# A change to a kernel

A Trainium2 kernel in raw Bass for eight cores. Each change is traced through the code before it is run; then its result is given, and at the end why.

## The inputs

From the reference program:

~~~python
D_MODEL = 2048
BATCH = 8
SEQ = 2048
DEPTH = 1
DEC_BATCH = 16
DEC_SEQ = 2048
PAST_LEN = 128
D_MIX = 2048
ATTN_HEADS = 8
ATTN_KV_HEADS = 2
ATTN_HEAD_DIM = 128
ATTN_WIDTH = ATTN_HEADS * ATTN_HEAD_DIM
KV_WIDTH = ATTN_KV_HEADS * ATTN_HEAD_DIM
MLSTM_HEADS = 4
MLSTM_QK_DIM = 128
MLSTM_V_DIM = 256
MLSTM_QK_WIDTH = MLSTM_HEADS * MLSTM_QK_DIM
MLSTM_WIDTH = MLSTM_HEADS * MLSTM_V_DIM
N_GATE_COLS = 4 * MLSTM_HEADS
GRID_W = 64
ROPE_THETA = 10000.0
Q_BLOCK = 128
CHUNK = 128
EPS = 1e-6
IN_SPLITS = (ATTN_WIDTH, KV_WIDTH, KV_WIDTH, ATTN_WIDTH,
             MLSTM_QK_WIDTH, MLSTM_QK_WIDTH, MLSTM_WIDTH, MLSTM_WIDTH, MLSTM_WIDTH,
             N_GATE_COLS)
D_IN_PROJ = ATTN_WIDTH + 2 * KV_WIDTH + ATTN_WIDTH + 2 * MLSTM_QK_WIDTH + 3 * MLSTM_WIDTH + N_GATE_COLS
kernel_name = "hymba_attn_mlstm_bidir_encoder"
def setup_inputs(seed: int = 0) -> dict:
    key = jax.random.key(seed)
    ks = jax.random.split(key, 9)
    x_prompt = jax.random.normal(ks[0], (BATCH, SEQ, D_MODEL), jnp.float32)
    x_sample = jax.random.normal(ks[1], (DEC_BATCH, DEC_SEQ, D_MODEL), jnp.float32)
    norm_g = 1.0 + 0.02 * jax.random.normal(ks[2], (DEPTH, D_MODEL), jnp.float32)
    w_in = jax.random.normal(ks[3], (DEPTH, D_MODEL, D_IN_PROJ), jnp.float32) * (D_MODEL ** -0.5)
    fb = jnp.linspace(3.0, 6.0, MLSTM_HEADS, dtype=jnp.float32)
    zb = jnp.zeros((MLSTM_HEADS,), jnp.float32)
    gate_base = jnp.concatenate([zb, fb, zb, fb])
    b_gates = gate_base[None, :] + 0.1 * jax.random.normal(ks[4], (DEPTH, N_GATE_COLS), jnp.float32)
    q_norm_g = 1.0 + 0.02 * jax.random.normal(ks[5], (DEPTH, ATTN_HEAD_DIM), jnp.float32)
    k_norm_g = 1.0 + 0.02 * jax.random.normal(ks[6], (DEPTH, ATTN_HEAD_DIM), jnp.float32)
    mlstm_norm_g = 1.0 + 0.02 * jax.random.normal(ks[7], (DEPTH, MLSTM_WIDTH), jnp.float32)
    w_out = jax.random.normal(ks[8], (DEPTH, D_MIX, D_MODEL), jnp.float32) * (D_MIX ** -0.5)
    return {"x_prompt": x_prompt, "x_sample": x_sample, "norm_g": norm_g, "w_in": w_in,
            "b_gates": b_gates, "q_norm_g": q_norm_g, "k_norm_g": k_norm_g,
            "mlstm_norm_g": mlstm_norm_g, "w_out": w_out}
~~~

## The kernel

This version passes the check below. Parts that the changes do not touch are left out, as marked.

~~~python
import numpy as np
from contextlib import ExitStack
import ml_dtypes
import concourse.bass as bass
import concourse.mybir as mybir
from concourse.bass_utils import run_bass_kernel_spmd
F32 = mybir.dt.float32
BF16 = mybir.dt.bfloat16
ALU = mybir.AluOpType
AF = mybir.ActivationFunctionType
AX = mybir.AxisListType
D = 2048
SEQ = 2048
NT = SEQ // 128
KC = D // 128
# ... lines 16 to 68 left out
def build_program(nseq=SEQ_PER_CORE):
    nc = bass.Bass("TRN2", target_bir_lowering=False)
    def din(name, shape, dt=F32):
        return nc.dram_tensor(name, shape, dt, kind="ExternalInput").ap()
# ... lines 73 to 86 left out
    xnd = nc.dram_tensor("xnd", [SEQ, D], BF16, kind="Internal").ap()
    with ExitStack() as es:
        pe, act, dve, pool, sp = nc.tensor, nc.scalar, nc.vector, nc.gpsimd, nc.sync
        def sb(name, shape, dt):
            return es.enter_context(nc.sbuf_tensor(name, shape, dt))
        def sem(name):
            return es.enter_context(nc.semaphore(name))
        hT = sb("hT", [128, NT, KC, 128], BF16)
        mixT = sb("mixT", [128, KC, SEQ], BF16)
# ... lines 96 to 99 left out
        gcol = sb("gcol", [128, KC], F32)
# ... lines 101 to 109 left out
        PP = [es.enter_context(nc.psum_tensor("PP%d" % i, [128, 1024], F32)) for i in range(4)]
        identb = cb[:, 0:128]
# ... lines 112 to 115 left out
        def bankb(i):
            return PP[i // 2].bitcast(BF16)[:, 1024 * (i % 2):1024 * (i % 2) + 1024]
        def csl(c):
            return slice(c * 128, (c + 1) * 128)
        mixflat = mixT[:, :, :].rearrange("p k t -> p (k t)")
        arflat = arena[:, :]
        def carve(region, off, shape, dt):
            n = int(np.prod(shape[1:]))
            nb = n * (4 if dt == F32 else 2)
            base, size = (arflat, ARENA) if region == 'ar' else (mixflat, 65536)
            assert off % 4 == 0 and off + nb <= size, (region, off, nb)
            v = base[:, off // 2:(off + nb) // 2]
            if dt == F32:
                v = v.bitcast(F32)
            if len(shape) == 3:
                v = v.rearrange("p (a b) -> p a b", a=shape[1])
            return v
        xin = [carve('ar', 8192 * i, [128, D], F32) for i in range(3)] + [carve('mx', 8192 * i, [128, D], F32) for i in range(2)]
        xn0 = [carve('ar', 24576 + 4096 * i, [128, D], BF16) for i in range(2)] + [carve('mx', 16384, [128, D], BF16)]
        PA = PP[2].bitcast(BF16).rearrange("p (k e) -> p k e", k=KC)
        xf = [carve('mx', 49152 + 8192 * i, [128, D], F32) for i in range(2)]
        xnm = [carve('ar', 23552 + 4096 * i, [128, D], BF16) for i in range(2)]
        qT = [carve('mx', 32768 + 8192 * i, [128, 2, SEQ], BF16) for i in range(2)]
        kT = [carve('mx', 49152 + 4096 * i, [128, SEQ], BF16) for i in range(2)]
# ... lines 140 to 145 left out
        obf = [carve('ar', o, [128, 4, 128], BF16) for o in (28672, 29696, 22528, 23552)]
        acc = [bank(4).rearrange("p (q e) -> p q e", q=2), bank(5).rearrange("p (q e) -> p q e", q=2)]
        xg = [carve('ar', 32768 + 1536 * i, [128, 3, 128], F32) for i in range(2)]
        t1 = [carve('ar', 35840 + 1536 * i, [128, 3, 128], F32) for i in range(2)]
        t2 = [carve('mx', 24576 + 1536 * i, [128, 3, 128], F32) for i in range(2)]
        tab = [carve('ar', 38912 + 1024 * i, [128, 2, 128], F32) for i in range(2)]
        qr = [carve('mx', 29696 + 768 * i, [128, 3, 128], BF16) for i in range(4)]
# ... lines 153 to 165 left out
        kxb = [carve('ar', 19968 + 256 * i, [128, 128], BF16) for i in range(4)]
        Pm = [[carve('ar', 20992 + 512 * i + 256 * d, [128, 128], BF16) for d in range(2)] for i in range(2)]
        Csf = [carve('ar', 22016 + 768 * i, [128, 257], BF16) for i in range(2)]
        ob = [carve('ar', 23552 + 512 * i, [128, 256], BF16) for i in range(2)]
        soz = [carve('ar', 24576 + 2048 * i, [128, 512], F32) for i in range(2)]
# ... lines 171 to 177 stand in the diff
        w_first = [sem("w_first%d" % i) for i in range(4)]
# ... lines 179 to 198 stand in the diff
            return 64 * s + 16 * p + T + 1
        def vz(s, p, T):
            return 64 * s + 16 * p + T + 1
        def vt(s, t):
# ... lines 203 to 212 stand in the diff
            return 64 * s + 16 * h + c + 1
        def vu(s, h, c):
            return 60 * s + 15 * h + c + 1
# ... lines 216 to 249 left out
        def nheads(p):
            return 3 if p % 2 == 0 else 2
# ... lines 252 to 267 left out
        def unit_bank(s, p, u):
            return 6 if p == 3 and u < 8 else 6 + u % 2
        def lead_mark(k):
            return 16 * 4 * (4, 9)[k] // 12
        def weight(s, p, u):
            kind, pw, T = units(s, p)[u]
# ... lines 274 to 292 left out
        quotas = {(s_, p_): quota_table(s_, p_) for s_ in range(nseq) for p_ in range(4)}
        ready = {}
        for s_ in range(nseq):
            for p_ in range(4):
# ... lines 297 to 302 stand in the diff
            return zp[T] if early(s, p, T) else zb[T % 8]
        def where(t):
            p, r = divmod(t, 64)
            n, j = divmod(r, 8)
            return p, n % 2, n // 2, j
        def block_of(t):
            return t // 8 - 1 if t % 8 == 0 and t >= 8 else None
        G1, G2, G3, GT = 205, 209, 213, 192
        def pre(s, h, tb, place):
            if s + 1 >= nseq or h == 3:
                return None
# ... lines 314 to 333 stand in the diff
                ncol = 512 if nh == 3 else 256
                W = wslot(qname(p), s)
# ... lines 336 to 345 stand in the diff
                for kc in range(KC):
                    if s + p + T == 0 and kc % 4 == 0:
                        pe.wait_ge(w_first[kc // 4], 16)
                    m = pe.matmul(bank(b)[:, 0:ncol], hT[:, T, kc, :], W[:, kc, 0:ncol], start=(kc == 0), stop=(kc == KC - 1))
                    if kc == KC - 1:
                        m.then_inc(p_q, 1)
                    yield
            def z_unit(s, p, T, b, half=0):
                W = wslot('Z%d' % p, s)
                if T == 0:
                    pe.wait_ge(weights_in('Z%d' % p, s), vw('Z%d' % p, s))
                for kc in range(KC):
                    m = pe.matmul(bank(b)[:, 256 * half:256 * half + 256], hT[:, T, kc, :], W[:, kc, :],
                                  start=(kc == 0), stop=(kc == KC - 1))
# ... lines 360 to 384 stand in the diff
                                pe.wait_ge(d_z, vz(0, 0, 1 + i))
                            for _ in z_unit(0, 0, T - 7 + i, 6 + i // 2, i % 2):
                                pass
                            ring[6 + i // 2] = ('Z', 0, T - 7 + i)
            def filler(s, p):
                for u, (kind, pw, T) in enumerate(units(s, p)):
# ... lines 391 to 402 stand in the diff
                    else:
                        yield from z_unit(s, pw, T, b)
            def scores(s, t):
                p, hh, qb, j = where(t)
# ... lines 407 to 416 stand in the diff
                m.then_inc(p_sc, 1)
            def values(s, t):
                p, hh, qb, j = where(t)
# ... lines 420 to 422 left out
                for k in range(2):
# ... lines 424 to 428 left out
                    for u in range(2):
                        for e in range(2):
                            qi = 2 * k + e
                            m = pe.matmul(acc[k][:, e, 0:129], PT[t % NPT][:, 512 * u + 128 * qi:512 * u + 128 * qi + 128],
                                          vx[p // 2][:, 2 * j + u, :], start=(j == 0 and u == 0 and e == 0), stop=(j == 7 and u == 1 and e == 1))
                    if k == 0 and j == 7:
                        m.then_inc(p_pa, 1)
                m.then_inc(p_pv, 1)
            def gate_products(s, t):
                pg = bank(7)
                if 2 <= t - GT < 10:
                    i = t - GT - 2
# ... lines 441 to 451 stand in the diff
                                          start=(kc == 0), stop=(kc == KC - 1), tile_position=(0, 32 * j))
                    if i == 7:
                        m.then_inc(p_g, 1)
                elif t == G1:
                    pe.wait_ge(d_g, vg(s, 1))
# ... lines 457 to 470 left out
            def attention(s):
                fil, done = None, 0
                for t in range(258):
                    p, j = t // 64, t % 64
                    if t == 0:
                        fil, done = filler(s, 0), 16 * lead(s, 0)
                        for i in range(done):
# ... lines 478 to 484 stand in the diff
                    if t + 1 < 256:
                        scores(s, t + 1)
                    while t < 256 and done < quotas[s, p][j]:
                        next(fil)
# ... lines 489 to 494 stand in the diff
                    elif t >= 2 and t % 8 != 2:
                        values(s, t - 2)
            def state_b(s, h, c):
                if c < NT - 1:
                    pe.wait_ge(d_ub, vst(s, h, c + 1))
# ... lines 500 to 517 left out
            def states(s, h):
                W = wslot('QKV%d' % h, s)
                pe.wait_ge(weights_in('QKV%d' % h, s), vw('QKV%d' % h, s))
                for tb in (3, 2, 1, 0):
                    for which in range(2):
                        b = 1 - which
                        if tb < 3:
                            if which == 0:
                                pe.wait_ge(a_mq, 16 * s + 4 * h + 3 - tb)
                            else:
                                pe.wait_ge(d_mk, 16 * s + 4 * h + 3 - tb)
                        elif h == 0:
                            pe.wait_ge(a_ex, vt(s, 255))
                        else:
                            pe.wait_ge(d_h, vh(s, h - 1, 14))
# ... lines 533 to 538 stand in the diff
                        i = 15 - c
                        if c == 0:
                            pe.wait_ge(a_v, vh(s, h, 13))
# ... lines 542 to 547 stand in the diff
                            pe.wait_ge(d_z, vz(s, 3, 15))
                            pe.wait_ge(d_g, vg(s, 14))
                        else:
                            pe.wait_ge(d_h, vh(s, h - 1, 15))
                            pe.wait_ge(d_sz, vh(s, h - 1, 14 + i if i < 2 else 15))
# ... lines 553 to 618 left out
            def project(s):
                for k in range(64):
                    nb, T = divmod(k, NT)
                    W = wslot('OUT%d' % nb, s)
# ... lines 623 to 630 stand in the diff
                        pe.wait_ge(d_y, 64 * s + k - 3)
                    else:
                        pe.wait_ge(d_h, vh(s, 3, 15))
                    for kc in range(KC):
                        m = pe.matmul(bank(k % 4), mixT[:, kc, csl(T)], W[:, kc, :], start=(kc == 0), stop=(kc == KC - 1))
# ... lines 636 to 641 stand in the diff
                attention(s)
# ... lines 643 to 646 left out
        def scalar_program():
            def x_square(s, T, src, junk):
                b = T % 2
                if s == 0:
                    act.wait_ge(ld_x[T % 5], 16 * (T // 5 + 1))
                    if T >= 3:
                        act.wait_ge(p_xt, 2 * (T - 2))
                else:
                    act.wait_ge(ld_xf[1 - b], 16 * (8 * (s - 1) + T // 2 + 1))
# ... lines 656 to 666 stand in the diff
            def x_scale(s, T, src, dst):
# ... lines 668 to 671 left out
            def q_square(s, p, T, b):
                nh = nheads(p)
                pv = bank(b)
                c_ss = 8 + 4 * (T % 2)
# ... lines 676 to 689 stand in the diff
                    a = act.copy(vx[p // 2][:, T, 0:128], pv[:, 384:512])
                a.then_inc(a_qs, 1)
            def z_tanh(s, p, T, b):
                act.wait_ge(p_z, vz(s, p, T))
                if T >= 8 and not early(s, p, T - 8):
                    act.wait_ge(d_n5, vb(s, 8 * p + 2 * (T // 4) - 3))
# ... lines 696 to 800 left out
            def outputs(s, h):
# ... lines 802 to 808 stand in the diff
                        act.wait_ge(d_so, vh(s, h, c - 1))
                        if c >= 3:
                            act.wait_ge(p_ot, vh(s, h, c - 3))
                        act.activation(ob[i], soz[i][:, 0:256], AF.Square, accum_out=st[:, 64 + i:65 + i]).then_inc(a_os, 1)
# ... lines 813 to 838 left out
        def vector_program():
            def x_var(s, T):
# ... lines 841 to 844 left out
                dve.tensor_scalar(st[:, 2 + b:3 + b], st[:, b:b + 1], 1.0 / D, EPS, ALU.mult, ALU.add).then_inc(d_rl, 1)
            def x_scale(s, T, src, dst):
                b = T % 2
# ... lines 848 to 857 stand in the diff
                nh, r = nheads(p), T % 2
                dve.wait_ge(p_q, vq(s, p, T))
                if vq(s, p, T) > 2:
                    dve.wait_ge(g_t2, vq(s, p, T) - 2)
                    dve.wait_ge(d_t1, vq(s, p, T) - 2)
                dve.tensor_tensor(xg[r][:, 0:nh, :], bank(b)[:, 0:nh * 128].rearrange("p (h e) -> p h e", h=nh), gqk[:, 0:nh, :],
                                  ALU.mult).then_inc(d_xg, 1)
            def q_cos(s, p, T):
                nh, r = nheads(p), T % 2
# ... lines 867 to 872 left out
            def q_sum(s, p, T):
                nh, r = nheads(p), T % 2
                dve.wait_ge(a_qs, vq(s, p, T))
                if vq(s, p, T) > 2:
                    dve.wait_ge(g_rq, vq(s, p, T) - 2)
                dve.tensor_scalar(st[:, 24 + 4 * r:24 + 4 * r + nh], st[:, 8 + 4 * r:8 + 4 * r + nh], 1.0 / 128, EPS,
                                  ALU.mult, ALU.add).then_inc(d_rq, 1)
# ... lines 880 to 890 stand in the diff
            def early_gate(T):
                dve.wait_ge(a_th, vz(0, 0, T + 1))
                dve.scalar_tensor_tensor(zpair[T // 2], zpair[T // 2], 1.0, bank(6 + T // 2 % 2), ALU.add, ALU.mult).then_inc(d_z, 2)
            def first_pass(s):
                if s == 0:
                    x_var(0, 0)
# ... lines 897 to 909 stand in the diff
                        x_var(0, T + 3)
                    if s == 0 and T in (8, 12):
                        for i in range(2):
# ... lines 913 to 927 stand in the diff
                        dve.reciprocal(den[0], acc[0][:, :, 128:129].rearrange("p q e -> p (q e)")).then_inc(d_r4, 1)
                        dve.wait_ge(d_r4, vb(s, b))
                    else:
                        dve.wait_ge(p_pv, vt(s, 8 * b + 7))
                        dve.reciprocal(den[1], acc[1][:, :, 128:129].rearrange("p q e -> p (q e)")).then_inc(d_r5, 1)
# ... lines 933 to 940 left out
            def gate_steps(s, t):
# ... lines 942 to 1000 left out
                elif t == GT + 31:
                    dve.wait_ge(a_g, 5 * s + 4)
                    dve.tensor_tensor(eXl[:, :, :], eX[:, :, :], lam[:, :, :], ALU.mult).then_inc(d_g, 1)
                    dve.tensor_tensor(tA, bb, Mx, ALU.add).then_inc(d_g, 1)
            def attention(s):
                for t in range(-1, 258):
                    if t == -1:
                        for u, (kind, pw, T) in enumerate(units(s, 0)[:lead(s, 0)]):
# ... lines 1009 to 1015 stand in the diff
                                q_sum(s, pw, T)
                            else:
                                z_gate(s, pw, T, b)
                        continue
                    for p, T, b in at(s, t - 2, 'A'):
                        if t - 2 >= 0:
                            q_sum(s, p, T)
                    for p, T, b in at(s, t - 1, 'A'):
                        if t - 1 >= 0:
                            q_cos(s, p, T)
                    for p, T, b in at(s, t, 'A'):
# ... lines 1027 to 1032 stand in the diff
            def state_b(s, h, c):
                pd = bank(5)[:, 0:257]
# ... lines 1035 to 1041 stand in the diff
                else:
                    dve.wait_ge(g_csb, vst(s, h, c + 1))
                    dve.wait_ge(d_ub, vst(s, h, c + 1))
                    dve.scalar_tensor_tensor(Ub, Ub, lam[:, c, 4 + h:5 + h], pd, ALU.mult, ALU.add).then_inc(d_ub, 1)
# ... lines 1046 to 1049 left out
            def pre_var(s, h, tb, place):
                T = pre(s, h, tb, place)
                if T is not None:
                    x_var(s + 1, T)
            def pre_scale(s, h, tb, place):
                T = pre(s, h, tb, place)
# ... lines 1056 to 1061 stand in the diff
                    for c in range(4 * tb + 3, 4 * tb - 1, -1):
                        i = 15 - c
# ... lines 1064 to 1066 left out
                        tp = bankb(4)[:, 0:128]
# ... lines 1068 to 1139 left out
            def project(s):
                for k in range(64):
                    b = k % 4
                    dve.wait_ge(p_o, 64 * s + k + 1)
                    dve.wait_ge(ld_res[b], 16 * (16 * s + k // 4 + 1))
# ... lines 1145 to 1156 stand in the diff
                attention(s)
                for h in range(4):
# ... lines 1159 to 1161 left out
        def gpsimd_program():
# ... lines 1163 to 1169 left out
            def q_sin(s, p, T):
                nh, r = nheads(p), T % 2
# ... lines 1172 to 1178 left out
            def q_root(s, p, T):
                nh, r = nheads(p), T % 2
# ... lines 1181 to 1263 left out
            def states(s, h):
# ... lines 1265 to 1276 left out
                for i in range(NT):
# ... lines 1278 to 1280 left out
                    if i % 4 == 0 and pre(s, h, tb, 0) is not None:
                        x_root(s + 1, pre(s, h, tb, 0))
                    if i % 4 == 2 and pre(s, h, tb, 1) is not None:
# ... lines 1284 to 1290 stand in the diff
                    saved('QKV%d' % h)
                    load('QKV%d' % (h + 1))
                for c in range(NT + 1):
                    if c + 1 < NT:
                        pool.wait_ge(d_uf, vu(s, h, c))
# ... lines 1296 to 1316 left out
        def sync_program():
# ... lines 1318 to 1322 left out
            def rope_load(s, p, T):
                if p == 4:
                    return
                if 16 * p + T >= 2:
                    pp, TT = divmod(16 * p + T - 2, 16)
                    sp.wait_ge(d_t1, vq(s, pp, TT))
                    sp.wait_ge(g_t2, vq(s, pp, TT))
# ... lines 1330 to 1342 stand in the diff
            def save(nm):
                if nseq > 1:
# ... lines 1345 to 1374 left out
            def pre_load(s, T):
                if T == 0:
                    sp.wait_ge(p_pv, vt(s, 127))
                elif T == 1:
                    sp.wait_ge(p_pv, vt(s, 255))
                elif T < NT:
                    sp.wait_ge(a_xs, vp(s + 1, T - 2))
# ... lines 1382 to 1408 stand in the diff
                    if t == 200 and s + 1 < nseq:
# ... lines 1410 to 1433 left out
            def outputs(s, h):
# ... lines 1435 to 1440 left out
                elif s > 0:
                    sp.wait_ge(p_v, vh(s, h, 15))
# ... lines 1443 to 1454 stand in the diff
            def project(s):
                sp.wait_ge(p_oz, vh(s, 3, 15))
                sp.wait_ge(wp_['OUT1'], 64)
# ... lines 1458 to 1466 stand in the diff
                    nb, T = divmod(k, NT)
                    if T == 0 and nb in (1, 2):
# ... lines 1469 to 1471 left out
                    if k == 48 and s + 1 < nseq:
                        sp.wait_ge(p_o, 64 * s + 48)
                        load('AB0', s + 1)
                    if s + 1 < nseq and k == 4:
# ... lines 1476 to 1481 stand in the diff
                        res_load(s, k + 4)
            for s in range(nseq):
# ... lines 1484 to 1527 left out
~~~

## The check

Each version is built for the chip and then run in the instruction-level simulator with its race detector on. The run must end, and the outputs must be finite and agree with the reference within bounds. A version can fail by a data race, a semaphore race, a deadlock, NaN or inf, wrong values, a read of memory that it has not written, or a refusal by the build. The simulator fills memory that was never written with NaN and refuses most reads of bytes that still belong to an earlier tile.

## Change 1, to the kernel above

~~~diff
--- before.py
+++ after.py
@@ -171,7 +171,8 @@
         hA = [carve('ar', 28672 + 1024 * i, [128, 256], F32) for i in range(2)]
         Uf = carve('ar', 39936, [128, 257], F32)
         Ub = carve('ar', 22016, [128, 257], F32)
-        xres = [carve('ar', 30720 + 2048 * i, [128, 512], F32) for i in range(4)]
+        xnb = [carve('ar', 24576 + 4096 * i, [128, D], BF16) for i in range(2)]
+        xres = [carve('ar', 8192 + 2048 * i, [128, 512], F32) for i in range(4)]
         ysb = [carve('ar', 2048 * i, [128, 512], F32) for i in range(4)]
         wp_ = {nm: sem("wp_" + nm) for nm in wcols}
         w_ = {nm: sem("w_" + nm) for nm in wcols if nm != 'G'}
@@ -179,20 +180,18 @@
         c_a, c_g, c_b, c_f = sem("c_a"), sem("c_g"), sem("c_b"), sem("c_f")
         ld_x = [sem("ld_x%d" % i) for i in range(5)]
         ld_xf = [sem("ld_xf%d" % i) for i in range(2)]
-        st_xn, ld_hT = [sem("st_xn%d" % i) for i in range(2)], [sem("ld_hT%d" % i) for i in range(4)]
+        st_xn, ld_xn = [sem("st_xn%d" % i) for i in range(2)], [sem("ld_xn%d" % i) for i in range(2)]
         ld_rope = [sem("ld_rope%d" % i) for i in range(2)]
-        ld_qx = [sem("ld_qx%d" % i) for i in range(4)]
-        ld_mx = [sem("ld_mx%d" % i) for i in range(4)]
         ld_res = [sem("ld_res%d" % i) for i in range(4)]
         st_y = [sem("st_y%d" % i) for i in range(4)]
-        p_xt, p_q, p_qx, p_z, p_sc, p_pv, p_pa, p_g = (sem("p_" + n) for n in ("xt", "q", "qx", "z", "sc", "pv", "pa", "g"))
+        p_xt, p_q, p_qx, p_mt, p_z, p_sc, p_pv, p_pa, p_g = (sem("p_" + n) for n in ("xt", "q", "qx", "mt", "z", "sc", "pv", "pa", "g"))
         p_qk, p_c0, p_v, p_kx, p_st, p_fr, p_nu, p_oz, p_ot, p_o = (sem("p_" + n) for n in ("qk", "c0", "v", "kx", "st", "fr", "nu", "oz", "ot", "o"))
         a_ss, a_xs, a_qs, a_th, a_ex, a_g, a_mq, a_v, a_h, a_oz, a_os, a_mx = (
             sem("a_" + n) for n in ("ss", "xs", "qs", "th", "ex", "g", "mq", "v", "h", "oz", "os", "mx"))
-        d_rl, d_xs, d_hT, d_xg, d_t1, d_rq, d_ta, d_qx, d_z, d_r4, d_n4, d_r5, d_n5 = (
-            sem("d_" + n) for n in ("rl", "xs", "hT", "xg", "t1", "rq", "ta", "qx", "z", "r4", "n4", "r5", "n5"))
-        d_g, d_mk, d_kx, d_ub, d_pm, d_uf, d_mx, d_dn, d_hr, d_h, d_so, d_sz, d_rm, d_ob, d_y, d_hX, d_w = (
-            sem("d_" + n) for n in ("g", "mk", "kx", "ub", "pm", "uf", "mx", "dn", "hr", "h", "so", "sz", "rm", "ob", "y", "hX", "w"))
+        d_rl, d_xs, d_hT, d_xg, d_t1, d_rq, d_ta, d_qx, d_mt, d_z, d_r4, d_n4, d_r5, d_n5 = (
+            sem("d_" + n) for n in ("rl", "xs", "hT", "xg", "t1", "rq", "ta", "qx", "mt", "z", "r4", "n4", "r5", "n5"))
+        d_g, d_mk, d_kx, d_ub, d_pm, d_uf, d_mx, d_dn, d_hr, d_h, d_so, d_sz, d_rm, d_ob, d_y, d_w = (
+            sem("d_" + n) for n in ("g", "mk", "kx", "ub", "pm", "uf", "mx", "dn", "hr", "h", "so", "sz", "rm", "ob", "y", "w"))
         g_rs, g_t2, g_rq, g_qr, g_two, g_one, g_csb, g_csf, g_rm, g_w = (
             sem("g_" + n) for n in ("rs", "t2", "rq", "qr", "two", "one", "csb", "csf", "rm", "w"))
         def vq(s, p, T):
@@ -203,10 +202,6 @@
             return 256 * s + t + 1
         def vb(s, b):
             return 32 * s + b + 1
-        def vqx(s, p, T):
-            done = sum(16 * (3 if pp % 2 == 0 else 2) * (4 if (ss, pp) < (s, p) else T // 4 + 1)
-                       for ss in range(s + 1) for pp in (1, 2, 3) if (ss, pp) <= (s, p))
-            return done
         def vrope(s, p, T):
             return 16 * (32 * s + 8 * p + T // 2 + 1)
         def vh(s, h, c):
@@ -297,6 +292,19 @@
                 for u_, un_ in enumerate(units(s_, p_)):
                     j_ = -1 if u_ < lead(s_, p_) else [n >= 16 * (u_ + 1) for n in quotas[s_, p_]].index(True)
                     ready.setdefault((s_, 64 * p_ + j_), []).append(un_ + (unit_bank(s_, p_, u_),))
+        turns, last_bank = {}, 7
+        for s_ in range(nseq):
+            due = []
+            for t_ in range(256):
+                p_, j_ = divmod(t_, 64)
+                done_ = quotas[s_, p_][j_]
+                if done_ > 0:
+                    last_bank = unit_bank(s_, p_, (done_ - 1) // 16)
+                due += [('Q', pw_, T_) for k_, pw_, T_, b_ in ready.get((s_, -1 if t_ == 0 else t_ - 3), []) if k_ == 'A' and t_ != 2]
+                if t_ % 8 == 3 and t_ > 8:
+                    due.append(('M', 0, t_ // 8 - 1))
+                if due and (p_ < 3 or done_ % 16 == 0):
+                    turns[s_, t_] = due.pop(0) + (6 if p_ == 3 and j_ < 40 else 13 - last_bank,)
         def at(s, t, kind):
             return [(p, T, b) for k, p, T, b in ready.get((s, t), []) if k == kind]
         def zt(s, p, T):
@@ -314,20 +322,28 @@
             order = ([(3, 0), (2, 0), (2, 1), (1, 0), (0, 0)], [(3, 0), (2, 0), (2, 1), (1, 0), (1, 1), (0, 0)],
                      [(3, 0), (3, 1), (2, 0), (1, 0), (0, 0)])[h]
             return (0, 5, 11)[h] + order.index((tb, place)) if (tb, place) in order else None
+        def vx_(s, T):
+            return 32 * s + 2 * T
         def vp(s, T):
             return 16 * s + T + 1
         def tensor_program():
             ring = {6: None, 7: None}
-            def x_transpose(T):
+            def x_transpose(s, T):
                 for half in range(2):
-                    if half == 0:
+                    if s > 0:
+                        pe.wait_ge(ld_xn[T % 2], 16 * (8 * (s - 1) + T // 2 + 1))
+                        if T == 0 and half == 0:
+                            pe.wait_ge(d_uf, vu(s - 1, 3, 14))
+                        elif T == 0:
+                            pe.wait_ge(a_mx, vh(s - 1, 3, 15))
+                    elif half == 0:
                         pe.wait_ge(a_xs, vp(0, T))
                     else:
                         pe.wait_ge(d_xs, vp(0, T))
                     if T > 0:
-                        pe.wait_ge(d_hT, 2 * T - 1 + half)
+                        pe.wait_ge(d_hT, vx_(s, T) - 1 + half)
                     for kc in range(8 * half, 8 * half + 8):
-                        m = pe.transpose(PA[:, kc, :], xn0[T % 3][:, csl(kc)], identb)
+                        m = pe.transpose(PA[:, kc, :], (xn0[T % 3] if s == 0 else xnb[T % 2])[:, csl(kc)], identb)
                     m.then_inc(p_xt, 1)
             def q_unit(s, p, T, b):
                 nh = nheads(p)
@@ -336,10 +352,8 @@
                 if T == 0 and s + p > 0:
                     pe.wait_ge(weights_in(qname(p), s), vw(qname(p), s))
                 if p == 0:
-                    if s == 0:
-                        pe.wait_ge(d_hT, 2 * T + 2)
-                    elif T == 0:
-                        pe.wait_ge(d_hX, 16 * s)
+                    pe.wait_ge(d_hT, vx_(s, T) + 2)
+                    if s > 0 and T == 0:
                         pe.wait_ge(d_y, 64 * s)
                     if T >= 3:
                         pe.wait_ge(a_qs, vq(s, 0, T - 3))
@@ -360,25 +374,51 @@
                     if kc == KC - 1:
                         m.then_inc(p_z, 1)
                     yield
-            def q_transpose(s, T):
-                tp = bankb(2)[:, 0:384].rearrange("p (h e) -> p h e", h=3)
-                pe.wait_ge(g_qr, vq(s, 0, T))
-                if T > 0:
-                    pe.wait_ge(d_qx, 16 * s + T)
-                for h in range(3):
+            def q_transpose(s, p, T, b):
+                nh = nheads(p)
+                tp = bankb(b)[:, 0:128 * nh].rearrange("p (h e) -> p h e", h=nh)
+                pe.wait_ge(g_qr, vq(s, p, T))
+                if p == 0 and T > 0:
+                    pe.wait_ge(d_qx, vq(s, 0, T - 1))
+                for h in range(nh):
                     m = pe.transpose(tp[:, h, :], qr[T % 4][:, h, :], identb)
                 m.then_inc(p_qx, 1)
+            def mix_transpose(s, n, b):
+                pe.wait_ge(d_n5, vb(s, n))
+                for qi in range(4):
+                    m = pe.transpose(bankb(b)[:, csl(qi)], obf[n % 4][:, qi, :], identb)
+                m.then_inc(p_mt, 1)
+            def bank_free(s, b):
+                if ring[b] is not None:
+                    was, p_was, T_was = ring[b]
+                    if was == 'A':
+                        pe.wait_ge(a_qs, vq(s, p_was, T_was))
+                    elif was == 'Z':
+                        pe.wait_ge(d_z, vz(s, p_was, T_was))
+                    elif was == 'Q':
+                        pe.wait_ge(d_qx, vq(s, p_was, T_was))
+                    else:
+                        pe.wait_ge(d_mt, vb(s, T_was))
+            def turn(s, t):
+                if (s, t) in turns:
+                    kind, p, T, b = turns[s, t]
+                    bank_free(s, b)
+                    ring[b] = (kind, p, T)
+                    if kind == 'Q':
+                        q_transpose(s, p, T, b)
+                    else:
+                        mix_transpose(s, T, b)
             def first_pass(s):
                 if s == 0:
                     pe.wait_ge(c_a, 32)
-                    x_transpose(0)
+                    x_transpose(0, 0)
                 for T in range(NT):
                     if s == 0 and T + 1 < NT:
-                        x_transpose(T + 1)
+                        x_transpose(0, T + 1)
                     for _ in q_unit(s, 0, T, (0, 1, 3)[T % 3]):
                         pass
                     if T >= 2:
-                        q_transpose(s, T - 2)
+                        q_transpose(s, 0, T - 2, 2)
                     if s == 0 and T in (7, 11):
                         for i in range(4):
                             if T == 11 and i % 2 == 0:
@@ -391,12 +431,7 @@
                     b = unit_bank(s, p, u)
                     if p == 3 and u == 9:
                         pe.wait_ge(d_g, vg(s, 14))
-                    elif ring[b] is not None:
-                        was, p_was, T_was = ring[b]
-                        if was == 'A':
-                            pe.wait_ge(a_qs, vq(s, p_was, T_was))
-                        else:
-                            pe.wait_ge(d_z, vz(s, p_was, T_was))
+                    bank_free(s, b)
                     ring[b] = (kind, pw, T)
                     if kind == 'A':
                         yield from q_unit(s, pw, T, b)
@@ -407,10 +442,9 @@
                 if t >= 2:
                     pe.wait_ge(a_ex, vt(s, t - 2))
                 if t % 64 == 0 and p == 0:
-                    pe.wait_ge(d_qx, 16 * s + 16)
-                elif p > 0 and hh == 0:
-                    for T in sorted(set((range(4 * qb, 4 * qb + 4) if j == 0 else ())) | set((2 * j, 2 * j + 1) if qb == 0 else ())):
-                        pe.wait_ge(ld_qx[T % 4], vqx(s, p, T))
+                    pe.wait_ge(d_qx, vq(s, 0, 15))
+                elif p > 0 and hh == 0 and (j == 0 or (qb == 0 and p % 2 == 0)):
+                    pe.wait_ge(d_qx, vq(s, p, max(4 * qb + 3, 2 * j + 1 if qb == 0 and p % 2 == 0 else 0)))
                 for u in range(2):
                     m = pe.matmul(spair[t % 2][:, 512 * u:512 * u + 512], kT[p // 2][:, csl(2 * j + u)],
                                   qT[p % 2][:, hh, 512 * qb:512 * qb + 512], start=True, stop=True)
@@ -441,11 +475,7 @@
                     if i == 0:
                         pe.wait_ge(g_w, 1)
                         pe.wait_ge(wp_['G'], 16)
-                        was, pw, iw = ring[7]
-                        if was == 'A':
-                            pe.wait_ge(a_qs, vq(s, pw, iw))
-                        else:
-                            pe.wait_ge(d_z, vz(s, pw, iw))
+                        bank_free(s, 7)
                     for kc in range(2 * i, 2 * i + 2):
                         for j in range(4):
                             m = pe.matmul(pg[32 * j:32 * j + 32, :], Wg[:, kc, :], hT[:, 4 * j:4 * j + 4, kc, :],
@@ -478,7 +508,7 @@
                             next(fil)
                             for k in range(2):
                                 if i == lead_mark(k):
-                                    q_transpose(s, 14 + k)
+                                    q_transpose(s, 0, 14 + k, 2)
                         scores(s, 0)
                     elif j == 0 and t < 256:
                         fil, done = filler(s, p), 0
@@ -489,6 +519,7 @@
                         done += 1
                     if p == 3:
                         gate_products(s, t)
+                    turn(s, t)
                     if t >= 2 and t % 8 == 3:
                         values(s, t - 3)
                         values(s, t - 2)
@@ -533,6 +564,8 @@
                         for kc in range(KC):
                             m = pe.matmul(bank(b), W[:, kc, csl(which)], hT[:, 4 * tb:4 * tb + 4, kc, :], start=(kc == 0), stop=(kc == KC - 1))
                         m.then_inc(p_qk, 1)
+                        if tb == 3 and h == 0 and which == 0:
+                            mix_transpose(s, 31, 3)
                         if tb == 3 and h > 0:
                             out_transpose(s, h - 1, 14 + which)
                     for c in range(4 * tb + 3, 4 * tb - 1, -1):
@@ -542,6 +575,8 @@
                             pe.wait_ge(a_mq, 16 * s + 4 * h + 4)
                             pe.matmul(bank(7)[:, 0:128], kTm[:, csl(0)], qTm[:, csl(0)], start=True, stop=True).then_inc(p_c0, 1)
                         b = (6, 7, 2, 3)[i % 4]
+                        if h == 0 and i == 3:
+                            pe.wait_ge(d_mt, vb(s, 31))
                         if i >= 4:
                             pe.wait_ge(a_v, vh(s, h, i - 4))
                         elif h == 0:
@@ -623,8 +658,7 @@
                     if T == 0:
                         pe.wait_ge(weights_in('OUT%d' % nb, s), vw('OUT%d' % nb, s))
                     if k == 0:
-                        for i in range(4):
-                            pe.wait_ge(ld_mx[i], 128 * (s + 1))
+                        pe.wait_ge(d_mt, vb(s, 31))
                     if nb == 0:
                         pe.wait_ge(a_mx, vh(s, 3, T))
                     if k >= 4:
@@ -636,6 +670,8 @@
                     m.then_inc(p_o, 1)
                     if k < 2:
                         out_transpose(s, 3, 14 + k)
+                    if s + 1 < nseq and 2 <= k < 50 and k % 3 == 2:
+                        x_transpose(s + 1, (k - 2) // 3)
             for s in range(nseq):
                 ring[6] = ring[7] = None
                 first_pass(s)
@@ -656,11 +692,10 @@
                     if T > 1:
                         act.wait_ge(st_xn[1 - b], 16 * (8 * (s - 1) + T // 2))
                     elif T == 0:
-                        act.wait_ge(ld_mx[0], 128 * s)
-                        act.wait_ge(ld_mx[1], 128 * s)
+                        act.wait_ge(p_mt, vb(s - 1, 29))
                         act.wait_ge(p_pv, vt(s - 1, 251))
                     else:
-                        act.wait_ge(ld_mx[3], 128 * s)
+                        act.wait_ge(p_mt, vb(s - 1, 31))
                 if vp(s, T) > 2:
                     act.wait_ge(d_rl, vp(s, T) - 2)
                 act.activation(junk, src, AF.Square, accum_out=st[:, b:b + 1]).then_inc(a_ss, 1)
@@ -676,14 +711,8 @@
                 act.wait_ge(d_xg, vq(s, p, T))
                 if vq(s, p, T) > 2:
                     act.wait_ge(d_rq, vq(s, p, T) - 2)
-                if p == 0 and T >= 4:
-                    act.wait_ge(p_qx, 16 * s + T - 3)
-                elif p == 1 and T < 4:
-                    act.wait_ge(p_qx, 16 * s + T + 13)
-                elif p > 0 and T >= 4:
-                    act.wait_ge(ld_qx[T % 4], vqx(s, p, T - 4))
-                elif p > 1:
-                    act.wait_ge(ld_qx[T % 4], vqx(s, p - 1, T + 12))
+                if vq(s, p, T) > 64 * s + 4:
+                    act.wait_ge(p_qx, vq(s, p, T) - 4)
                 for h in range(nh):
                     a = act.activation(qr[T % 4][:, h, :], pv[:, csl(h)], AF.Square, accum_out=st[:, c_ss + h:c_ss + h + 1])
                 if nh == 3:
@@ -802,7 +831,6 @@
                 if s + 1 < nseq and h < 3:
                     for i in range(2):
                         act.wait_ge(st_xn[i], 16 * (8 * s + ((2, 3), (5, 6), (8, 8))[h][i]))
-                act.wait_ge(ld_mx[3], 128 * (s + 1))
                 for c in range(NT + 2):
                     if 1 <= c <= NT:
                         i = (c - 1) % 2
@@ -848,10 +876,10 @@
                 dve.wait_ge(g_rs, vp(s, T))
                 dve.wait_ge(a_ss, vp(s, T))
                 dve.tensor_scalar(dst[:, 1024:2048], src[:, 1024:2048], st[:, 4 + b:5 + b], None, ALU.mult).then_inc(d_xs, 1)
-            def x_evict(T):
+            def x_evict(s, T):
                 for half in range(2):
                     ks = slice(8 * half, 8 * half + 8)
-                    dve.wait_ge(p_xt, 2 * T + half + 1)
+                    dve.wait_ge(p_xt, vx_(s, T) + half + 1)
                     dve.tensor_tensor(hT[:, T, ks, :], PA[:, ks, :], gcol[:, ks].unsqueeze(2).to_broadcast([128, 8, 128]),
                                       ALU.mult).then_inc(d_hT, 1)
             def q_gain(s, p, T, b):
@@ -880,11 +908,25 @@
                 dve.wait_ge(g_t2, vq(s, p, T))
                 dve.wait_ge(d_t1, vq(s, p, T))
                 dve.tensor_tensor(t1[r][:, 0:nh, :], t1[r][:, 0:nh, :], t2[r][:, 0:nh, :], ALU.add).then_inc(d_ta, 1)
-            def q_evict(s, T):
-                tp = bankb(2)[:, 0:384].rearrange("p (h e) -> p h e", h=3)
-                dve.wait_ge(p_qx, 16 * s + T + 1)
-                dve.tensor_copy(qT[0][:, :, csl(T)], tp[:, 0:2, :])
-                dve.tensor_copy(kT[0][:, csl(T)], tp[:, 2, :]).then_inc(d_qx, 1)
+            def q_evict(s, p, T, b):
+                nh = nheads(p)
+                tp = bankb(b)[:, 0:128 * nh].rearrange("p (h e) -> p h e", h=nh)
+                dve.wait_ge(p_qx, vq(s, p, T))
+                v = dve.tensor_copy(qT[p % 2][:, :, csl(T)], tp[:, 0:2, :])
+                if nh == 3:
+                    v = dve.tensor_copy(kT[p // 2][:, csl(T)], tp[:, 2, :])
+                v.then_inc(d_qx, 1)
+            def mix_evict(s, n, b):
+                p, hh, qb, _ = where(8 * n)
+                dve.wait_ge(p_mt, vb(s, n))
+                dve.tensor_copy(mixT[:, 2 * p + hh, 512 * qb:512 * qb + 512], bankb(b)[:, 0:512]).then_inc(d_mt, 1)
+            def turn_evict(s, t):
+                if (s, t) in turns:
+                    kind, p, T, b = turns[s, t]
+                    if kind == 'Q':
+                        q_evict(s, p, T, b)
+                    else:
+                        mix_evict(s, T, b)
             def z_gate(s, p, T, b):
                 dve.wait_ge(a_th, vz(s, p, T))
                 dve.scalar_tensor_tensor(zt(s, p, T), zt(s, p, T), 1.0, bank(b)[:, 0:256], ALU.add, ALU.mult).then_inc(d_z, 1)
@@ -897,13 +939,13 @@
                     x_scale(0, 0, xin[0], xn0[0])
                     x_var(0, 1)
                     dve.wait_ge(c_g, 16)
-                    x_evict(0)
+                    x_evict(0, 0)
                     x_scale(0, 1, xin[1], xn0[1])
                     x_var(0, 2)
                     dve.wait_ge(c_b, 80)
                 for T in range(NT):
                     if s == 0 and T + 1 < NT:
-                        x_evict(T + 1)
+                        x_evict(0, T + 1)
                     if s == 0 and T + 2 < NT:
                         x_scale(0, T + 2, xin[(T + 2) % 5], xn0[(T + 2) % 3])
                     if s == 0 and T + 3 < NT:
@@ -913,15 +955,15 @@
                             early_gate(T - 8 + 2 * i)
                     q_gain(s, 0, T, (0, 1, 3)[T % 3])
                     if T >= 2:
-                        q_evict(s, T - 2)
+                        q_evict(s, 0, T - 2, 2)
                     q_cos(s, 0, T)
                     q_sum(s, 0, T)
             def block_end(s, b):
                 p, hh, qb, _ = where(8 * b)
                 den = [st[:, 84 + 4 * (b % 2) + 2 * k:86 + 4 * (b % 2) + 2 * k] for k in range(2)]
                 dve.wait_ge(d_z, vz(s, p, 4 * qb + 3))
-                if 8 * s + b // 4 > 0:
-                    dve.wait_ge(ld_mx[b % 4], 16 * (8 * s + b // 4))
+                if b >= 4:
+                    dve.wait_ge(p_mt, vb(s, b - 4))
                 for k in range(2):
                     if k == 0:
                         dve.wait_ge(p_pa, vb(s, b))
@@ -1009,7 +1051,7 @@
                             b = unit_bank(s, 0, u)
                             for k in range(2):
                                 if lead_mark(k) // 16 == u:
-                                    q_evict(s, 14 + k)
+                                    q_evict(s, 0, 14 + k, 2)
                             if kind == 'A':
                                 q_gain(s, pw, T, b)
                                 q_cos(s, pw, T)
@@ -1027,6 +1069,7 @@
                         q_gain(s, p, T, b)
                     for p, T, b in at(s, t, 'Z'):
                         z_gate(s, p, T, b)
+                    turn_evict(s, t)
                     gate_steps(s, t)
                     if block_of(t - 1) is not None:
                         block_end(s, block_of(t - 1))
@@ -1035,7 +1078,7 @@
                 dve.wait_ge(p_st, vst(s, h, c))
                 if c == NT - 1:
                     if h == 0:
-                        dve.wait_ge(ld_mx[2], 128 * (s + 1))
+                        dve.wait_ge(p_mt, vb(s, 30))
                     if s + h > 0:
                         dve.wait_ge(g_csb, vst(s, h, c) - 1)
                     dve.tensor_copy(Ub, pd).then_inc(d_ub, 1)
@@ -1056,6 +1099,8 @@
                 if T is not None:
                     x_scale(s + 1, T, xf[1 - T % 2], xnm[1 - T % 2])
             def states(s, h):
+                if h == 0:
+                    mix_evict(s, 31, 3)
                 for tb in (3, 2, 1, 0):
                     dve.wait_ge(p_qk, 32 * s + 8 * h + 2 * (3 - tb) + 2)
                     dve.tensor_copy(kTm[:, 512 * tb:512 * tb + 512], bank(0)).then_inc(d_mk, 1)
@@ -1145,12 +1190,8 @@
                     if 16 * s + k // 4 > 0:
                         dve.wait_ge(st_y[b], 16 * (16 * s + k // 4))
                     dve.tensor_tensor(ysb[b], bank(b), xres[b], ALU.add).then_inc(d_y, 1)
-                    if s + 1 < nseq and k >= 8 and (k - 8) % 3 == 0 and k < 8 + 3 * KC:
-                        kc = (k - 8) // 3
-                        if kc == 0:
-                            for i in range(4):
-                                dve.wait_ge(ld_hT[i], 64 * (s + 1))
-                        dve.tensor_scalar(hT[:, :, kc, :], hT[:, :, kc, :], gcol[:, kc:kc + 1], None, ALU.mult).then_inc(d_hX, 1)
+                    if s + 1 < nseq and 2 <= k < 50 and k % 3 == 2:
+                        x_evict(s + 1, (k - 2) // 3)
             dve.memset(st[:, 81:82], 0.0).then_inc(d_w, 1)
             for s in range(nseq):
                 first_pass(s)
@@ -1284,7 +1325,7 @@
                         x_root(s + 1, pre(s, h, tb, 1))
                 keep_state_b(s, h, 1)
             def outputs(s, h):
-                pool.wait_ge(ld_mx[2], 128 * (s + 1))
+                pool.wait_ge(p_mt, vb(s, 31))
                 pool.wait_ge(g_csb, vst(s, h, 1))
                 if s == 0 and h < 3:
                     pool.wait_ge(p_v, vh(0, h, 15))
@@ -1330,13 +1371,6 @@
                 sp.dma_start(out=tab[T % 2], in_=c_rope[T]).then_inc(ld_rope[T % 2], 16)
             def rope_after(s, p, T):
                 rope_load(s, p + (T + 2) // 16, (T + 2) % 16)
-            def q_turn(s, p, T):
-                nh = nheads(p)
-                cs = csl(T)
-                sp.wait_ge(g_qr, vq(s, p, T))
-                outs = [qT[p % 2][:, 0, cs], qT[p % 2][:, 1, cs], kT[p // 2][:, cs]][:nh]
-                for h, o in enumerate(outs):
-                    sp.dma_start(out=o, in_=qr[T % 4][:, h, :], transpose=True).then_inc(ld_qx[T % 4], 16)
             def load(nm, s):
                 for k in pieces(nm):
                     sp.dma_start(out=wslot(nm, s)[:, k, :], in_=wd[nm][:, k, :]).then_inc(w_[nm], 16)
@@ -1382,27 +1416,16 @@
                     sp.wait_ge(d_xs, vp(s + 1, T - 2))
                 if T < NT:
                     sp.dma_start(out=xf[1 - T % 2], in_=x[s + 1, csl(T), :]).then_inc(ld_xf[1 - T % 2], 16)
-            def mix_turn(s, b):
-                p, hh, qb, _ = where(8 * b)
-                sp.wait_ge(d_n5, vb(s, b))
-                sp.dma_start(out=mixT[:, 2 * p + hh, 512 * qb:512 * qb + 512].rearrange("p (q e) -> p q e", q=4),
-                             in_=obf[b % 4].rearrange("p q e -> p (q e)"), transpose=True).then_inc(ld_mx[b % 4], 16)
             def attention(s):
                 for t in range(-1, 260):
                     if t == -1:
                         for kind, pw, T in units(s, 0)[:lead(s, 0)]:
                             if kind == 'A':
                                 rope_after(s, pw, T)
-                                q_turn(s, pw, T)
                         continue
                     for p, T, b in at(s, t - 2, 'A'):
                         if t - 2 >= 0:
                             rope_after(s, p, T)
-                    for p, T, b in at(s, t - 3, 'A'):
-                        if t - 3 >= 0:
-                            q_turn(s, p, T)
-                    if block_of(t - 3) is not None:
-                        mix_turn(s, block_of(t - 3))
                     if t == 192:
                         sp.wait_ge(p_sc, vt(s, 191))
                         sp.dma_start(out=cfT, in_=c_f32[:]).then_inc(c_f, 16)
@@ -1443,12 +1466,13 @@
                     load('QKV%d' % (h + 1), s)
                 if s == 0 and h > 0:
                     save('OZ%d' % h)
-                if h == 3 and s + 1 < nseq:
-                    for i in range(2):
-                        sp.wait_ge(st_xn[i], 128 * (s + 1))
-                    for T in range(NT):
-                        sp.wait_ge(p_oz, vh(s, 3, T))
-                        sp.dma_start(out=hT[:, T, :, :], in_=xnd[csl(T), :], transpose=True).then_inc(ld_hT[T % 4], 16)
+            def xn_load(s, T):
+                if T < 2:
+                    sp.wait_ge(d_ob, vh(s, 3, 15))
+                    sp.wait_ge(st_xn[1 - T % 2], 128 * (s + 1))
+                else:
+                    sp.wait_ge(p_xt, vx_(s + 1, T) - 2)
+                sp.dma_start(out=xnb[T % 2], in_=xnd[csl(T), :]).then_inc(ld_xn[T % 2], 16)
             def res_load(s, k):
                 nb, T = divmod(k, NT)
                 sp.dma_start(out=xres[k % 4], in_=x[s, csl(T), 512 * nb:512 * nb + 512]).then_inc(ld_res[k % 4], 16)
@@ -1458,9 +1482,7 @@
                 if s == 0 and nseq > 1:
                     sp.wait_ge(w_['OZ3'], 64)
                 load('OUT1', s)
-                sp.wait_ge(d_h, vh(s, 3, 15))
                 sp.wait_ge(p_nu, vh(s, 3, 15))
-                sp.wait_ge(d_so, vh(s, 3, 15))
                 for k in range(4):
                     res_load(s, k)
                 for k in range(64):
@@ -1476,6 +1498,8 @@
                         sp.wait_ge(g_csf, vu(s, 3, 14))
                         sp.dma_start(out=tab[0], in_=c_rope[0]).then_inc(ld_rope[0], 16)
                         sp.dma_start(out=tab[1], in_=c_rope[1]).then_inc(ld_rope[1], 16)
+                    if s + 1 < nseq and k < 48 and k % 3 == 0:
+                        xn_load(s, k // 3)
                     sp.wait_ge(d_y, 64 * s + k + 1)
                     sp.dma_start(out=y[s, csl(T), 512 * nb:512 * nb + 512], in_=ysb[k % 4]).then_inc(st_y[k % 4], 16)
                     if k + 4 < 64:
~~~

### Trace

1. Hunks in order.
 - `xres` moves from 'ar' 30720 to 8192..16384. `xnb` is new, two slots at 24576 and 28672.
 - `ld_hT`, `ld_qx`, `ld_mx` and `d_hX` go. `ld_xn`, `p_mt` and `d_mt` come. `vqx` goes.
 - `turns` schedules one Q or M transpose per attention step, in bank 6 or 7.
 - `x_transpose` and `x_evict` take `s` and serve sequence s+1 during `project`, through PA (banks 4 and 5).
 - `q_transpose`, `mix_transpose`, `bank_free` and `turn` come on PE; `q_evict`, `mix_evict` and `turn_evict` on DVE.
 - The score and gate waits are rewritten, and `states` gains a `d_mt` wait. ACT, DVE and Pool waits on `ld_mx` become `p_mt` waits, but for the one in ACT's `outputs`, which goes.
 - SP loses `q_turn`, `mix_turn` and the transposing hT load, and gains `xn_load`. `project` drops its `d_h` and `d_so` waits.

2. Do the M counts meet? `t_ % 8 == 3 and t_ > 8` gives t=11 block 0, t=19 block 1, and t=251 block 30. Block 31 has its own `mix_transpose(s, 31, 3)`. That is 32 per sequence, issued in order, and `vb(s, n)` = 32s+n+1 matches p_mt and d_mt. If block 30 stayed in `due` at t=255, every later `p_mt` wait would hang. In pass 3 a turn needs `done_ % 16 == 0`, which holds once the pass's last unit is complete. The quota table is left out, so the drain is not provable, but nothing printed shows a leftover.

3. Do the Q counts meet? Pass 0 gives 16, each of passes 1 to 3 gives 16, so 64 per sequence, as in `vq`. The duplicate of ready[-1] at t=2 is excluded by `t_ != 2`. At s=0, p=1, T=0, `q_square` waits p_qx ≥ 13, which is the transpose of (0,12), the last reader of qr slot 0. For T=3 it waits for 16, and (0,15) is transposed at `lead_mark(1)` = 48. T=4 waits for 17, the first turn. The slot distance of four is kept.

4. Can a turn overwrite a unit still being formed? In passes 0 to 2 the last-touched unit sits in `last_bank`, and the turn takes 13 − last_bank, the other of 6 and 7. `bank_free` there waits `a_qs`, `d_z`, `d_qx` or `d_mt` by what ring holds. An A unit is also read by DVE's `q_gain`, but ACT waits `d_xg` before its squares, so `a_qs` covers both readers. In pass 3 before j=40 the turn shares bank 6 with the units, and `done_ % 16 == 0` means no group is open. The gate products own bank 7, and step t=194 calls `bank_free(s, 7)`, which also covers a late pass-2 turn.

5. Is bank 7 free at pass 3, j ≥ 40? If unit 9 has begun, PE has passed `d_g` ≥ vg(s,14). If not, a turn in bank 7 would lack that wait. An even split gives done ≈ 123 of 192 at j=40, short of 144. The table is unseen, so this stays a small open risk rather than a finding.

6. Can PE and DVE wait on each other around a turn? PE step t issues scores t+1, fillers, gate products, turn, then values. DVE step t does q_sum for t−2, q_gain and z_gate for t, then `turn_evict`. Q from a unit ready at r is turned at r+3 or later, after DVE's q_sum at r+2, so `g_qr` can come. M for block n is turned at 8(n+1)+3 or later; `block_end(n)` runs at DVE step 8(n+1)+1, needing values(8n+7), which PE issues at that same numbered step. `block_end(b)` waits only for p_mt of b−4, about 30 steps old. No cycle appears; ACT's attention loop is left out.

7. Do scores read Q and K in time? For p=2, qb=0, j=7, the wait is vq(s,2,15), placed at PE step 134. A unit ready at 127 comes due at 130, so its turn fits unless several are queued. For odd p, kT[p//2] was finished for the previous pass, and j=0 with qb waits 4·qb+3. hh=1 follows hh=0 of the same qb and needs no further wait.

8. Is bank 3 safe for block 31? PE has waited `a_ex` at vt(s,255) before the first states matmul, so ACT has left banks 0 to 3. DVE evicts first in `states`, and i=3 (bank 3) waits `d_mt`. PE's `d_n5` of block 31 comes from DVE step 257, before DVE's `states`. This closes.

9. What replaces `ld_mx` before obf bytes are reused? xnm[1] (27648..31744) covers obf 0 and 1; x_square T=0 waits p_mt for block 29. T=1 writes 23552..27648, obf 3, and waits block 31. Ub (22016..23044) meets obf 2 and waits block 30. ACT's `ob` at 23552 lost its own wait, but it waits `d_so`, and DVE passed p_mt of block 31 in `states(s, 0)`.

10. `xn_load`: which rows and slots? Row T is stored under st_xn[1 − T%2], and both parities are waited to 128(s+1), T=0 for even rows and T=1 for odd. Suspicion: xnb[0] (24576..28672) overlaps xnm[0], whose odd-row stores are not waited at T=0. ACT's outputs for h=2 waited both sems to 16·(8s+8), and `d_ob` of head 3 follows that. `d_ob` at the last chunk should also follow the reads of soz and hA; those DVE lines are left out. For T=2 the wait is p_xt ≥ 32(s+1)+2, both halves of T=0; T=15 waits 32(s+1)+28, both halves of T=13. The PE thresholds on ld_xn, 16·(8s + T//2 + 1), match.

11. PA in `project`: T=0 half 0 is bank 4, half 1 bank 5, guarded by `d_uf` and `a_mx`. The last out_transpose goes out at k=1, before k=2. For T>0, d_hT ≥ 32(s+1)+2T−1+half is the same half of T−1. x_evict overwrites hT after p_xt, which PE raises after all hT matmuls of s. The last x_transpose is k=47, T=15. SP issues row T at k=3T, needing only y tiles before that; PE needs it after matmul 3T+2. No cycle.

12. xres at 8192: SP waits `p_nu` of (3,15). The tenants of that range are in left-out carves; `p_nu` covers a PE-read operand. No printed line contradicts it. xnb[1]'s tail above 30720 was covered by the dropped `d_h` and `d_so`; `d_ob` should come after both.

13. Operands: PE transposes write bf16 to PSUM in unit-step even runs, and DVE reads bf16 PSUM. The Trainium skill's PSUM page allows both, provided no two engines touch one bank and quadrant at once; the waits of step 4 provide that. The mixT block [e, 512] matches the old layout.

14. Weighing: no certain fault was found. The riskiest new access is the turn's write in bank 6 or 7 beside an open unit, closed by `13 - last_bank` with `bank_free(s, b)`. The open risks are the pass-3 drain and bank 7 at j=40 (hang or race), and the unseen tenants of 8192..16384. The forecast is that the version passes.

Verdict before the run: it passes the check (chance of passing: 76 in 100).

### Result

The version passed the check. It also gave the right result on a Trainium2 chip.

## Why change 1 passed

A near version deadlocked:

~~~text
DeadlockException: Deadlock detected!
simulate(): machine quiescent with 5 timeline(s) still parked — deadlock:
  Core 0: PE waits for ACT, ACT waits for PE.
  Core 0: PE is stuck at I-972 (EventSemaphore, just before kernel.py:386): a_qs (Sem191) is 20 and must be >= 21. ACT I-34531 (Activation, kernel.py:719) would add 1, but comes 2 instructions after I-34529, where ACT is stuck; 171 more instructions would add to it.
  Core 0: ACT is stuck at I-34529 (EventSemaphore, just before kernel.py:719): p_qx (Sem172) is 16 and must be >= 17. PE I-975 (Matmult, kernel.py:386) would add 1, but comes 3 instructions after I-972, where PE is stuck; 175 more instructions would add to it.
[cut]
~~~

From that version to this one:

~~~diff
--- before.py
+++ after.py
@@ -301,7 +301,5 @@
                 if done_ > 0:
                     last_bank = unit_bank(s_, p_, (done_ - 1) // 16)
-                due += [('Q', pw_, T_) for k_, pw_, T_, b_ in ready.get((s_, t_ - 3 if t_ > 3 else -1 if t_ == 3 else -2), []) if k_ == 'A']
-                if t_ == 3:
-                    due += [('Q', pw_, T_) for k_, pw_, T_, b_ in ready.get((s_, 0), []) if k_ == 'A']
+                due += [('Q', pw_, T_) for k_, pw_, T_, b_ in ready.get((s_, -1 if t_ == 0 else t_ - 3), []) if k_ == 'A' and t_ != 2]
                 if t_ % 8 == 3 and t_ > 8:
                     due.append(('M', 0, t_ // 8 - 1))
~~~

The easiest place to break is the loop between a turn's bank and the four `qr` slots. `q_square` for pass 1, T=4 waits `vq(s, p, T) - 4` = 17 on `p_qx`, the first turn's transpose. That turn first calls `bank_free`, which for an 'A' holder waits `a_qs` up to that unit. So Q of (1,0) must be placed before its bank holds (1,4).

The near version queued the lead units only at `t_ == 3`. Its message shows the ring: PE needs `a_qs` 21 = vq(0,1,4) at I-972, three instructions before the transpose that makes `p_qx` 17. ACT needs `p_qx` 17 at I-34529, two before the activation that makes `a_qs` 21. The only wait for `a_qs` that can stand just before that transpose is the turn's `bank_free`, so the bank that `13 - last_bank` named held (1,4): the fillers of steps 0 to 3 had already moved past it into the other bank. The quota table that moved them is not printed.

The passing line `-1 if t_ == 0 else t_ - 3` queues them at step 0, and `t_ != 2` stops a second entry. The first turn then meets a bank that does not yet hold (1,4) or a later 'A' unit, since the same ring would have stopped the run; the squares of (1,0) to (1,3) need `p_qx` of at most 16. The rule comes from the code, and the message confirms it.

The trace in hindsight. Step 3 came closest: it has "T=4 waits for 17, the first turn", but took it as slot distance and never joined it to step 4's `a_qs` wait. Step 6 tested only PE against DVE and said ACT's loop was left out, so the PE–ACT ring stayed unclosed.

Step 6, "turned at r+3 or later": lead units have r = -1 and come due at 0, r+1.

Step 1 lists `q_transpose` and `q_evict` as coming: both were there before and gained `p` and a bank. Step 11, "needing only y tiles before that": `xn_load` also waits `d_ob` and `st_xn` for T < 2 and `p_xt` of row T−2 after that, as step 10 has it; row T−2 is transposed at k = 3T−4, so no cycle follows.

Step 2, "every later `p_mt` wait would hang": without block 30, block 31's increment still makes 32s+31, so the count satisfies the waits for blocks 29 and 30; those for 31 hang.

Steps 2, 5, 10 and 12 rested on left-out lines or an assumed even split. The pass settles the drain, bank 7 at j=40 and the `xres` tenants for the simulator; the chip run gave the right result.

To carry over. When a static schedule places transposes in banks shared with matmul units, check for each first turn that the bank's holder can be drained without the very transpose about to be issued, counting both the bank wait and the ring-slot wait.
